# A change to a kernel

A Trainium2 kernel in Tile. Each change is traced through the code before it is run; then its result is given, and at the end why.

## The inputs

From the reference program:

~~~python
D_MODEL = 2048
BATCH = 1
SEQ = 256
DEPTH = 1
BRANCH_WIDTH = 1024
N_BRANCH = 3
A_HEADS = 8
A_KV_HEADS = 2
A_HEAD_DIM = 128
A_WIDTH = A_HEADS * A_HEAD_DIM
IDX_HEADS = 16
IDX_DIM = 64
TOPK_MAX = 256
IDX_SCALE = (IDX_DIM ** -0.5) * (IDX_HEADS ** -0.5)
A_SCALE = A_HEAD_DIM ** -0.5
B_HEADS = 8
B_Q_RANK = 512
B_KV_RANK = 256
B_NOPE = 128
B_ROPE = 64
B_QK_DIM = B_NOPE + B_ROPE
B_V = 128
B_WIDTH = B_HEADS * B_V
B_SCALE = B_QK_DIM ** -0.5
ROPE_THETA = 10000.0
N_MEM = 256
C_HEADS = 4
C_HEAD_DIM = 256
C_WIDTH = C_HEADS * C_HEAD_DIM
C_SCALE = C_HEAD_DIM ** -0.5
REL_BUCKETS = 32
REL_MAX_DIST = 128
Q_BLOCK = 128
EPS = 1e-6
IN_SIZES = (
    A_WIDTH,
    A_KV_HEADS * A_HEAD_DIM,
    A_KV_HEADS * A_HEAD_DIM,
    A_WIDTH,
    IDX_HEADS * IDX_DIM,
    IDX_DIM,
    IDX_HEADS,
    B_Q_RANK,
    B_KV_RANK,
    B_ROPE,
    B_WIDTH,
    C_WIDTH,
    C_WIDTH,
    N_BRANCH * D_MODEL,
)
IN_WIDTH = int(sum(IN_SIZES))
D_HGRN = D_MODEL // 2
CHUNK = 64
def setup_inputs(seed=0):
    out = dict(first_inputs(seed))
    for name, value in second_inputs(seed + 1).items():
        if name != "x":
            out[name + "_2"] = value
    return out
def setup_inputs(seed=0):
    import zlib
    import numpy as np
    out = dict(_drawn_inputs(seed))
    spreads = {}
    factors = {'norm_g': 3.949,
     'mem_norm_g': 8.0,
     'a_q_norm_g': 8.0,
     'a_k_norm_g': 8.0,
     'b_q_lat_norm_g': 8.0,
     'b_kv_lat_norm_g': 8.0,
     'b_q_norm_g': 8.0,
     'b_k_norm_g': 8.0,
     'c_q_norm_g': 8.0,
     'c_k_norm_g': 8.0,
     'hgrn_norm_w_2': 200.0,
     'ffn_norm_w_2': 83.983,
     'final_norm_w_2': 23.709,
     'rel_bias': 2.855,
     'attn_norm_w_2': 8.0}
    for name, (base, spread) in spreads.items():
        noise = np.random.default_rng([zlib.crc32(name.encode()), seed]).standard_normal(out[name].shape)
        drawn = base * np.exp(spread * noise) if base else spread * noise
        out[name] = __import__('jax').numpy.asarray(drawn.astype(out[name].dtype))
    for name, factor in factors.items():
        out[name] = (out[name] * factor).astype(out[name].dtype)
    return out
~~~

## The kernel

This version passes the check below. Parts that the changes do not touch are left out, as marked.

~~~python
import math
from collections import deque
from contextlib import ExitStack
import numpy as np
import concourse.bass as bass
import concourse.tile as tile
from concourse import mybir
F32 = mybir.dt.float32
F32R = mybir.dt.float32r
I32 = mybir.dt.int32
AF = mybir.ActivationFunctionType
ALU = mybir.AluOpType
AX = mybir.AxisListType
P = 128
S = 256
D = 2048
EPS = 1e-6
NEG = 1e30
SENT = float(np.finfo(np.float32).min)
A_SCALE = 128 ** -0.5
B_SCALE = 192 ** -0.5
C_SCALE = 256 ** -0.5
IDX_SCALE = (64 ** -0.5) * (16 ** -0.5)
KG = 2
RAW = 5
LA = 3
NSLOT = 30
WARM = 3
def thresholds():
    return [0 if b == 0 else (b if b <= 16 else math.ceil(16 * 8 ** ((b - 16) / 16) - 1e-9))
            for b in range(32)]
def shape_constants():
    c = {}
    c["k_ident"] = np.eye(P, dtype=np.float32)
    t = np.arange(P)
    tri = np.where(t[None, :] <= t[:, None], 0.0, -1.0).astype(np.float32)
    c["k_causal"] = np.concatenate([tri, np.zeros((P, P), np.float32), tri], 1)
    lev = []
# ... lines 39 to 45 left out
    k5[:, 0] = np.tile(thr, 4)
    for b in range(4):
        k5[32 * b:32 * b + 32, 1 + b] = 1.0
    c["k_bucket"] = k5
    inv = np.float32(1) / np.power(np.float32(10000), np.arange(0, 64, 2, dtype=np.float32) / np.float32(64))
    c["k_freq"] = np.tile(inv.astype(np.float32)[None], (P, 1))
    return c
MARKS = []
NOTES = {}
def note(ins):
    import sys
    f = sys._getframe(2)
    NOTES[ins.ins.name if hasattr(ins, "ins") else ins.name] = f"{f.f_code.co_name}:{f.f_lineno}<{f.f_back.f_code.co_name}:{f.f_back.f_lineno}"
class Slots:
    def __init__(self, pool, n):
        self.pool, self.free, self.of, self.peak, self.n = pool, deque(range(n)), {}, 0, n
    def get(self, shape, dtype, name):
        assert self.free, f"no slot for {name}: " + " ".join(sorted(v[2] for v in self.of.values()))
        i = self.free.popleft()
        t = self.pool.tile([P, 1024], dtype, name=name, tag=f"u{i}")
        n = math.prod(shape[1:])
        assert n <= 1024
        v = t[:, :n]
        if len(shape) == 3:
            v = v.rearrange("p (a b) -> p a b", a=shape[1])
        elif len(shape) == 4:
            v = v.rearrange("p (a b c) -> p a b c", a=shape[1], b=shape[2])
        self.of[id(v)] = (v, i, name)
        self.peak = max(self.peak, self.n - len(self.free))
        return v
    def put(self, *vs):
        for v in vs:
            self.free.append(self.of.pop(id(v))[1])
class Job:
    def __init__(self, name, xk, w, n0, n, evac, ks=None, needs=None, xw=None):
        self.name, self.xk, self.w, self.n0, self.n, self.evac = name, xk, w, n0, n, evac
        self.ks = ks
        self.needs = needs or {}
        self.xw = xw
class Builder:
    def __init__(self, nc, tc, I, out, ctx):
        self.nc, self.tc, self.I, self.out = nc, tc, I, out
        pool = lambda name, bufs, **k: ctx.enter_context(tc.tile_pool(name=name, bufs=bufs, **k))
# ... lines 89 to 92 left out
        self.pw = pool("work", 2)
# ... lines 94 to 96 left out
        self.slots = Slots(pool("slots", 1), NSLOT)
# ... lines 98 to 103 left out
    def cols(ap):
        return math.prod(ap.shape[1:])
    def act(self, out, in_, func=AF.Copy, **k):
        self.debt["a"] += self.cols(out) * 1.04e-3 + 0.2
        self.nc.scalar.activation(out, in_, func, **k)
    def tt(self, out, a, b, op, eng="v"):
        self.debt[eng] += self.cols(out) * (1.04e-3 if eng == "v" else 2.3e-3) + 0.08
        (self.nc.vector if eng == "v" else self.nc.gpsimd).tensor_tensor(out, a, b, op=op)
    def ts(self, out, a, s1, s2=None, op0=ALU.mult, op1=None, eng="v"):
        self.debt[eng] += self.cols(out) * 1.04e-3 + 0.08
        k = {} if op1 is None else {"op1": op1}
        (self.nc.vector if eng == "v" else self.nc.gpsimd).tensor_scalar(out, a, s1, s2, op0=op0, **k)
    def stt(self, out, a, s, b, op0, op1):
        self.debt["v"] += self.cols(out) * 1.04e-3 + 0.08
        self.nc.vector.scalar_tensor_tensor(out, a, s, b, op0=op0, op1=op1)
    def red(self, out, in_, op=ALU.add, negate=None):
        self.debt["v"] += self.cols(in_) * 1.04e-3 + 0.08
        k = {} if negate is None else {"negate": negate}
        self.nc.vector.tensor_reduce(out, in_, axis=AX.X, op=op, **k)
    def copy(self, out, in_, eng="v"):
        if eng == "a":
            self.act(out, in_)
        else:
            self.debt["v"] += self.cols(out) * 1.04e-3 + 0.08
            self.nc.vector.tensor_copy(out, in_)
    def mm(self, out, lhsT, rhs, start=True, stop=True):
        self.debt["p"] += self.cols(rhs) * 1.67e-3
        ins = self.nc.tensor.matmul(out, lhsT, rhs, start=start, stop=stop)
        note(ins)
    def tr(self, out, in_):
        self.debt["p"] += 0.107
        k = in_.shape[0]
        ins = self.nc.tensor.transpose(out, in_, self.ident if k == P else self.ident[:k, :k])
        note(ins)
    def ps(self):
        return self.psp.tile([P, 512], F32, name="sp")
    def work(self, shape, name, dtype=F32, bufs=None):
        if bufs is None and math.prod(shape[1:]) == 512:
            t = self.pw.tile([P, 512], dtype, name=name, tag="t2", bufs=6)
            if len(shape) == 3:
                t = t.rearrange("p (a b) -> p a b", a=shape[1])
            elif len(shape) == 4:
                t = t.rearrange("p (a b c) -> p a b c", a=shape[1], b=shape[2])
            return t
        return self.pw.tile(shape, dtype, name=name, tag=name, **({} if bufs is None else {"bufs": bufs}))
    def const(self, shape, name, dtype=F32):
        return self.pc.tile(shape, dtype, name=name, tag=name)
    def rstd(self, out, ss, width):
        n = self.cols(ss)
        t = self.work([P, 16], "rs_t", bufs=4)[:, :n]
        self.ts(t, ss, 1.0 / width, EPS, ALU.mult, ALU.add)
        self.debt["g"] += 2.0
        self.nc.gpsimd.tensor_tensor(out, t, self.cneg[:, :n], op=ALU.pow)
    def add(self, gen, urgent=False):
        (self.urgent if urgent else self.lanes).append([gen, 0])
    def done(self, ev):
        self.events.add(ev)
    def wait(self, *evs):
        while not all(e in self.events for e in evs):
            yield 1
    def _advance(self, lane):
        if lane[1] > 0:
            lane[1] -= 1
        if lane[1] > 0:
            return True
        try:
            r = next(lane[0])
            lane[1] = r
            return True
        except StopIteration:
            return False
    def side(self, force=False):
        self.urgent = [l for l in self.urgent if self._advance(l)]
        for l in list(self.lanes):
            if not force and max(self.debt["a"], self.debt["v"]) > 1.6:
                break
            if not self._advance(l):
                self.lanes.remove(l)
        for e, s in (("a", 1.5), ("v", 1.4), ("g", 2.6), ("p", 9.0)):
            self.debt[e] = max(0.0, self.debt[e] - s)
    def force(self, ev):
        n = 0
        while ev not in self.events:
            self.side(True)
            n += 1
            assert n < 3000, f"{ev} never comes"
    def drive(self):
# ... lines 191 to 202 left out
        for i in range(n):
            while d < min(n, i + LA + RAW):
# ... lines 205 to 207 left out
                r = self.praw.tile([P, KG, 512], F32, name="raw")[:, :len(ks), :j.n]
# ... lines 209 to 211 left out
            while s < min(n, i + LA + 1):
                j, _, ks, _, _ = chunks[s]
                r = raws.pop(s)
                wh = self.ph.tile([P, KG, 512], F32R, name="wh")[:, :len(ks), :j.n]
                wl = self.pl.tile([P, KG, 512], F32R, name="wl")[:, :len(ks), :j.n]
# ... lines 217 to 223 left out
            if first:
                pts = [self.pacc.tile([P, 512], F32, name="acc")[:, :j.n] for _ in range(2)]
            wh, wl = whs.pop(i)
            for part in range(2):
                for kk, k in enumerate(ks):
                    hi, lo = j.xk(k)
                    for t in range(2):
# ... lines 231 to 236 left out
                        else:
                            nc.tensor.matmul(pts[t], a, wl[:, kk], start=False, stop=last and kk == len(ks) - 1)
            if last:
                j.evac(pts)
            self.side()
    def gen_T(self, src, hi, lo, g=None, ev=None, free=(), nk=4):
        banks = []
        for b in range(nk // 2):
            p = self.ps()
            for jj in range(2):
                for t in range(2):
                    self.tr(p[:, jj * 256 + t * P:jj * 256 + (t + 1) * P], src(t, 2 * b + jj))
            banks.append(p)
        yield 1
        for b, p in enumerate(banks):
            if g is None:
                h, l = hi[:, 2 * b:2 * b + 2, :].rearrange("p a b -> p (a b)"), lo[:, 2 * b:2 * b + 2, :].rearrange("p a b -> p (a b)")
                self.act(h, p)
                self.tt(l, p, h.bitcast(F32), ALU.subtract)
            else:
                for jj in range(2):
                    j = 2 * b + jj
                    self.act(hi[:, j, :], p[:, jj * 256:(jj + 1) * 256], AF.Copy, scale=g(j))
                for jj in range(2):
                    j = 2 * b + jj
                    self.stt(lo[:, j, :], p[:, jj * 256:(jj + 1) * 256], g(j), hi[:, j, :].bitcast(F32), ALU.mult, ALU.subtract)
        if free:
            self.slots.put(*free)
        if ev:
            self.done(ev)
    def evac_scaled(self, dst, rs):
        def f(pts):
            n = pts[0].shape[1]
            self.act(dst[:, 0, :n], pts[0], AF.Copy, scale=rs[:, 0:1])
            self.ts(dst[:, 1, :n], pts[1], rs[:, 1:2])
        return f
    def hilo(self, nk, name):
        hs = [self.slots.get([P, 4, 256], F32R, f"{name}h{i}") for i in range(nk // 4)]
        ls = [self.slots.get([P, 4, 256], F32R, f"{name}l{i}") for i in range(nk // 4)]
        return hs, ls
    @staticmethod
    def xk(hs, ls):
        return lambda k: (hs[k // 4][:, k % 4, :], ls[k // 4][:, k % 4, :])
    def head_ss(self, out, src, groups, width):
        sq = self.work([P, 1024], "sq", bufs=1)[:, :groups * width].rearrange("p (g w) -> p g w", g=groups)
        self.act(sq, src, AF.Square)
        self.red(out, sq)
    def attend(self, rounds):
        st = {}
        def s0(r):
            L = self.ps().rearrange("p (j s) -> p j s", j=2)
            r["logits"](L)
            r["L"] = L
        def s1(r):
            ns, L = r["ns"], r.pop("L")
            src = L[:, :, :ns]
            if r["add"] is not None:
                lg = self.work([P, 2, 256], "lg")[:, :, :ns]
                self.tt(lg, src, r["add"], ALU.add)
                src = lg
            nm = self.work([P, 2], "nm")
            sm = self.work([P, 2], "sm", bufs=4)
            self.red(nm, src, ALU.max, True)
            p = self.work([P, 2, 256], "prob")
            for j in range(2):
                self.act(p[:, j, :ns], src[:, j, :], AF.Exp, bias=nm[:, j:j + 1], accum_out=sm[:, j:j + 1])
            r["P"], r["sm"] = p, sm
        def s2(r):
            p, nst = r.pop("P"), r["ns"] // P
            pt = self.ps().rearrange("p (j b t) -> p j b t", j=2, b=2)
            for j in range(2):
                for b in range(nst):
                    self.tr(pt[:, j, b, :], p[:, j, b * P:(b + 1) * P])
            r["PT"] = pt
        def s3(r):
            pt, nst = r.pop("PT"), r["ns"] // P
            sb = self.work([P, 2, 2, P], "pT")
            self.act(sb[:, :, :nst, :], pt[:, :, :nst, :])
            r["PTs"] = sb
        def s4(r):
            sb, nst, dv = r.pop("PTs"), r["ns"] // P, r["dv"]
            o = self.ps()[:, :2 * dv].rearrange("p (j d) -> p j d", j=2)
            for j in range(2):
                for b in range(nst):
                    self.mm(o[:, j, :], sb[:, j, b, :], r["v"](j, b), start=b == 0, stop=b == nst - 1)
            r["O"] = o
        def s5(r):
            o, dv = r.pop("O"), r["dv"]
            rs = self.work([P, 2], "rsum")
            self.nc.vector.reciprocal(rs, r.pop("sm"))
            self.tt(r["out"], o, rs.unsqueeze(2).to_broadcast([P, 2, dv]), ALU.mult)
        stages = [s0, s1, s2, s3, s4, s5]
        for n in range(len(rounds) + len(stages) - 1):
            for i in reversed(range(len(stages))):
                if 0 <= n - i < len(rounds):
                    stages[i](rounds[n - i])
            yield 1
    def constants(self):
        nc, I = self.nc, self.I
        self.ident = self.const([P, P], "ident")
        nc.scalar.dma_start(self.ident, I["k_ident"])
        self.vr0 = self.slots.get([P, P], F32, "vr0")
        nc.scalar.dma_start(self.vr0[:16], I["mem_norm_g"][0].rearrange("(k p) -> k p", p=P))
        self.cneg = self.const([P, 16], "cneg")
        nc.vector.memset(self.cneg, -0.5)
        self.vT0 = self.const([P, 16], "vT0")
    def constants2(self):
        nc, I = self.nc, self.I
# ... lines 345 to 352 left out
        for n, r in rows:
            src = I[n][0]
            if n == "conv_w_2":
                src = src.rearrange("j (k p) -> (j k) p", p=P)
            else:
                src = src[:r * P].rearrange("(k p) -> k p", p=P)
            nc.gpsimd.dma_start(vr[o:o + r, :], src)
            self.vcol[n] = o
            o += r
# ... lines 362 to 367 left out
        gpe = self.const([P, 2, 64], "gpe")
        for i, n in enumerate(("b_q_norm_g", "b_k_norm_g")):
            nc.gpsimd.dma_start(gpe[:, i, :], I[n][0, 128:192].partition_broadcast(P))
        rel = self.const([P, 2, 8], "rel")
# ... lines 372 to 409 left out
        self.ts(kk, kk, magic, op0=ALU.add)
# ... lines 411 to 458 left out
        dl = self.const([P, 8], "dl")
        self.tt(dl, rel[:, 0, :], rel[:, 1, :], ALU.subtract)
        db = tmp[:, 0:224]
        self.nc.vector.memset(db, 0.0)
# ... lines 463 to 466 left out
        self.copy(self.dbh, db)
        self.tt(self.dbl, db, self.dbh.bitcast(F32), ALU.subtract)
        self.slots.put(tmp, tmi)
        self.done("bucket")
    def warm(self):
        z = self.work([P, 512], "warm")
        self.nc.vector.memset(z, 0.0)
        p = self.ps()
        for _ in range(WARM):
            self.nc.tensor.matmul(p[:, :256], z[:, :P], z[:, :256], start=True, stop=True)
        y = self.work([P, 512], "warm")
        self.act(y[:, :8], z[:, :8], AF.Square)
        p = self.ps()
        self.nc.tensor.transpose(p[:, :16], self.vr0[:16], self.ident[:16, :16])
        self.copy(self.vT0, p[:, :16])
        self.slots.put(self.vr0)
    def gen_in(self, src, name, g0, r, hs, ls, at, every):
        tiles = [self.slots.get([P, 2, 512], F32, f"{name}{c}") for c in range(4)]
        def load(c):
            self.nc.sync.dma_start(tiles[c], src[:, c * 512:(c + 1) * 512].rearrange("(b p) n -> p b n", p=P))
            self.done(f"{name}L{c}")
        if at < 0:
            load(0)
        for c in range(1 if at < 0 else 0, 4):
            self.pre.setdefault(max(at, 0) + every * c, []).append(lambda c=c: load(c))
        yield 0
        ss = self.const([P, 2, 4], f"ss_{name}")
        for c in range(4):
            t = tiles[c]
            yield from self.wait(f"{name}L{c}")
            yield from self.gen_T(lambda b, j: t[:, b, j * P:(j + 1) * P], hs[c], ls[c],
                                  g=lambda j: (self.vT0 if g0 is None else self.vT)[:, (g0 or 0) + 4 * c + j:(g0 or 0) + 4 * c + j + 1], ev=f"{name}T{c}")
            yield 1
            for b in range(2):
                sq = self.work([P, 1024], "sq", bufs=1)[:, :512]
                self.act(sq, t[:, b, :], AF.Square, accum_out=ss[:, b, c:c + 1])
            self.slots.put(t)
        s2 = self.const([P, 2], f"s2_{name}")
        self.red(s2, ss)
        self.rstd(r, s2, D)
        self.done(f"r_{name}")
    def gen_cT(self, blk, tag, g, dst, ev):
        ss = self.work([P, 2, 2], "ss4", bufs=4)
        for t in range(2):
            self.head_ss(ss[:, t, :], blk[:, t, :].rearrange("p (h w) -> p h w", h=2), 2, 256)
            yield 1
        rs = self.work([P, 2, 2], "rs4", bufs=4)
        self.rstd(rs.rearrange("p a b -> p (a b)"), ss.rearrange("p a b -> p (a b)"), 256)
        for t in range(2):
            v = blk[:, t, :].rearrange("p (h w) -> p h w", h=2)
            self.tt(v, v, rs[:, t, :].unsqueeze(2).to_broadcast([P, 2, 256]), ALU.mult, "g")
        yield 3
        banks = []
        for b in range(2):
            p = self.ps()
            for jj in range(2):
                for t in range(2):
                    self.tr(p[:, jj * 256 + t * P:jj * 256 + (t + 1) * P], blk[:, t, (2 * b + jj) * P:(2 * b + jj + 1) * P])
            banks.append(p)
        self.slots.put(blk)
        yield 1
        for b, p in enumerate(banks):
            self.act(dst[:, 2 * b, :], p[:, :256], AF.Copy, scale=g[:, 0:1])
            self.ts(dst[:, 2 * b + 1, :], p[:, 256:], g[:, 1:2])
        self.done(ev)
    def gen_C(self):
        sl = self.slots
# ... lines 534 to 543 left out
        rounds = []
        for b in range(2):
            for t in range(2):
                def logits(L, b=b, t=t):
                    for j in range(2):
                        for d in range(2):
                            self.mm(L[:, j, :], self.cqT[b][:, 2 * j + d, t * P:(t + 1) * P], self.ckT[b][:, 2 * j + d, :], start=d == 0, stop=d == 1)
# ... lines 551 to 556 left out
    def gen_bias(self):
        yield from self.wait("bucket")
        sl = self.slots
        self.bias = [sl.get([P, 8, P], F32, "bias0"), sl.get([P, 4, 256], F32, "bias1a"), sl.get([P, 4, 256], F32, "bias1b")]
        nc = self.nc
        dram = [self.pd.tile([8 * P, P * (i + 1)], F32, name=f"biasd{i}", tag=f"biasd{i}") for i in range(2)]
        def steps(G):
            ns = P * (G // 8 + 1)
            m = sl.get([P, 4, 256], F32R, "stepm")
            for j in range(4):
                g = 4 * G + j
                self.ts(m[:, j, :ns], self.posS[:, :ns], self.ptile[:, g:g + 1], None, ALU.is_le, eng="g")
            return m
# ... lines 570 to 596 left out
        sl = self.slots
# ... lines 598 to 628 left out
        for tt in (1, 0):
# ... lines 630 to 634 left out
            def s0(r):
                p = self.ps().rearrange("p (j s) -> p j s", j=nh)
                for i, h in enumerate(r["h"]):
                    hp, e = h // 2, h % 2
                    self.mm(p[:, i, :], iqT[hp // 4][64 * e:64 * e + 64, hp % 4, tt * P:(tt + 1) * P], ikT[64 * e:64 * e + 64, :ns])
                r["p"] = p
            def s1(r):
                z = self.work([P, 512], "relu")
                self.act(z, r.pop("p").rearrange("p j s -> p (j s)"), AF.Relu)
                r["z"] = z.rearrange("p (j s) -> p j s", j=nh)
            def s2(r):
                z = r.pop("z")
                for i, h in enumerate(r["h"]):
                    self.stt(acc, z[:, i, :], iw[:, tt, h:h + 1], cm if first[0] else acc, ALU.mult, ALU.add)
                    first[0] = False
# ... lines 650 to 657 left out
        for tt in (1, 0):
# ... lines 659 to 681 left out
        banks = []
# ... lines 683 to 696 left out
    def gen_A(self):
        sl = self.slots
# ... lines 699 to 703 left out
        for b in range(2):
# ... lines 705 to 707 left out
            sl.put(self.aq[b])
        yield from self.wait("bias")
        for i, x in enumerate(self.bias):
            ns = P if i == 0 else 256
            nh = 8 if i == 0 else 4
            for h in range(0, nh, 4):
                self.tt(x[:, h:h + 4, :], x[:, h:h + 4, :], self.am[min(i, 1)].unsqueeze(1).to_broadcast([P, 4, ns]), ALU.add, "g")
                yield 0
        self.o["a"] = [sl.get([P, 2, 512], F32, f"oa{b}") for b in range(2)]
        rounds = []
        for b in range(2):
            for t in range(2):
                for q in range(2):
                    def logits(L, b=b, t=t, q=q):
                        ns = P * (t + 1)
                        for j in range(2):
                            h = 2 * q + j
                            self.mm(L[:, j, :ns], qT[b][:, h, t * P:(t + 1) * P], kT[:, b, :ns])
                    rounds.append(dict(logits=logits, ns=P * (t + 1), dv=P,
                                       add=self.bias[0][:, 4 * b + 2 * q:4 * b + 2 * q + 2, :] if t == 0 else self.bias[1 + b][:, 2 * q:2 * q + 2, :],
                                       v=lambda j, st, b=b: self.akav[:, st, 256 + b * P:256 + (b + 1) * P],
                                       out=self.o["a"][b][:, t, 2 * q * P:(2 * q + 2) * P].rearrange("p (j d) -> p j d", j=2)))
        yield from self.attend(rounds)
        sl.put(*qT, kT, self.ctile, self.akav, *self.bias)
        self.done("o_a")
    def gen_lat(self):
        sl = self.slots
# ... lines 735 to 738 left out
        yield from self.gen_T(lambda t, j: mA[:, t, 80 + j * P:80 + (j + 1) * P] if j < 3 else mB[:, t, :P],
                              self.lqh, self.lql, g=lambda j: self.vT[:, gl + j:gl + j + 1], ev="latq")
        yield from self.gen_T(lambda t, j: mB[:, t, (1 + j) * P:(2 + j) * P], self.lkh, self.lkl,
                              g=lambda j: self.vT[:, gk + j:gk + j + 1], ev="latk", nk=2)
        sq = self.const([P, 2, 2], "sslat")
        skv = self.const([P, 2], "sskv")
        self.skpe = self.const([P, 2], "skpe")
        for t in range(2):
            def sqr(src, acc):
                w = self.work([P, 1024], "sq", bufs=1)[:, :src.shape[1]]
                self.act(w, src, AF.Square, accum_out=acc)
            sqr(mA[:, t, 80:464], sq[:, t, 0:1])
            sqr(mB[:, t, 0:128], sq[:, t, 1:2])
            sqr(mB[:, t, 128:384], skv[:, t:t + 1])
            sqr(mB[:, t, 384:448], self.skpe[:, t:t + 1])
        s1 = self.const([P, 2], "sq1")
        self.red(s1, sq)
        self.rstd(self.rq, s1, 512)
        self.rstd(self.rkv, skv, 256)
# ... lines 758 to 770 left out
    def gen_B(self):
        sl = self.slots
# ... lines 773 to 777 left out
        ct, sw = self.rope["q"]
        bc = lambda a, h: a.unsqueeze(2).to_broadcast([P, 2, h, a.shape[-1]])
        for b in range(4):
            yield from self.wait(f"uq{b}")
            x = self.uq[b].rearrange("p t (h w) -> p t h w", h=2)
            ss = self.work([P, 2, 4], "ss8", bufs=4)[:, 0, :]
            rs = self.work([P, 2, 4], "rs8", bufs=4)[:, 0, :]
            self.head_ss(ss, x.rearrange("p t h w -> p (t h) w"), 4, 192)
            self.rstd(rs, ss, 192)
# ... lines 787 to 837 left out
        rounds = []
        for b in range(4):
            for t in range(2):
                def logits(L, b=b, t=t):
                    ns = P * (t + 1)
                    for j in range(2):
                        h = 2 * (b % 2) + j
                        self.mm(L[:, j, :ns], qTn[b // 2][:, h, t * P:(t + 1) * P], kTn[b // 2][:, h, :ns], True, False)
                        self.mm(L[:, j, :ns], qTp[j][:, b, t * P:(t + 1) * P], kTp[:, b, :ns], False, True)
# ... lines 847 to 852 left out
    def block1(self):
        nc, I, sl = self.nc, self.I, self.slots
# ... lines 855 to 868 left out
        def start():
            yield from gmem
            yield from self.wait("vT")
            yield from gx
        self.add(start(), urgent=True)
# ... lines 874 to 876 left out
        jobs = self.jobs
        def block(store, ev, shape, rs, need=None):
            def evac(pts):
                if need:
                    self.force(need)
                t = sl.get(shape, F32, ev)
                store.append(t)
                self.evac_scaled(t, rs)(pts)
                self.done(ev)
            return evac
# ... lines 887 to 891 left out
                def e3(pts, e=e):
                    e(pts)
                    sl.put(*memh, *meml)
# ... lines 895 to 903 left out
        def e_mA(pts):
            self.mA = sl.get([P, 2, 464], F32, "mA")
            self.evac_scaled(self.mA, self.r1)(pts)
            self.done("ikw")
        def e_mB(pts):
            self.mB = sl.get([P, 2, 448], F32, "mB")
            self.evac_scaled(self.mB, self.r1)(pts)
            self.done("mB")
            self.lqh, self.lql = (sl.get([P, 4, 256], F32R, n) for n in ("lqh", "lql"))
            self.lkh, self.lkl = (sl.get([P, 2, 256], F32R, n) for n in ("lkh", "lkl"))
            self.add(self.gen_lat(), urgent=True)
        jobs.append(Job("mA", xk, w_in, 3584, 464, e_mA, k16))
        jobs.append(Job("mB", xk, w_in, 4048, 448, e_mB, k16))
        def e_ak(pts):
            self.akav = sl.get([P, 2, 512], F32, "akav")
            self.evac_scaled(self.akav, self.r1)(pts)
            self.done("akav")
# ... lines 921 to 934 left out
                def later():
                    yield 2
                    yield from self.gen_T(lambda t, j: o[:, t, j * P:(j + 1) * P], h, l, ev=f"u{n}{b}", free=(o,))
# ... lines 938 to 941 left out
        def g_evac(cb, n):
            def evac(pts):
                s = sl.get([P, 2, 512], F32, "sg")
                for t in range(2):
                    self.act(s[:, t, :], pts[t], AF.Sigmoid, scale=self.r1[:, t:t + 1])
                gate[cb, n] = s
                if cb == 3 and n == 2:
                    sl.put(*xh, *xl)
            return evac
        def y_evac(cb, n):
            def evac(pts):
# ... lines 953 to 959 left out
                    else:
                        y = self.work([P, 512], "yt")
                        self.tt(y, pts[t], s[:, t, :], ALU.mult)
                        self.tt(m[:, t, :], m[:, t, :], y, ALU.add, "g" if not (cb == 3 and n == 2) else "v")
                sl.put(s)
                if n == 2:
                    h, l = sl.get([P, 4, 256], F32R, f"mgh{cb}"), sl.get([P, 4, 256], F32R, f"mgl{cb}")
                    mT[cb] = (h, l)
                    def later():
                        yield 1
                        yield from self.gen_T(lambda t, j: m[:, t, j * P:(j + 1) * P], h, l, ev=f"mT{cb}", free=(m,))
                    self.add(later(), urgent=True)
                if cb == 3:
                    for b in range(2):
                        sl.put(*uT.pop(("cab"[n], b)))
            return evac
        mT = {}
        def latent_jobs():
            self.uq, self.kv = [], []
# ... lines 979 to 983 left out
                    def e4(pts, e=e):
                        e(pts)
                        sl.put(self.lqh, self.lql)
# ... lines 987 to 990 left out
            for b in range(4):
                e = block(self.kv, f"ukv{b}", [P, 2, 512], self.rkv, "lat")
                if b == 3:
                    def e5(pts, e=e):
                        e(pts)
                        sl.put(self.lkh, self.lkl)
# ... lines 997 to 999 left out
                jobs.append(Job(f"ukv{b}", lk, I["w_b_ukv"][0], b * 512, 512, e_, list(range(2)), {0: ["latk"]}))
        for i, nm in enumerate("cab"):
            n = "abc".index(nm)
            if nm == "a":
                latent_jobs()
            off = {"c": 6544, "a": 1536, "b": 4496}[nm]
            for b in range(2):
                jobs.append(Job(f"z{nm}{b}", xk, w_in, off + b * 512, 512, z_evac(nm, b), k16))
            for cb in range(4):
                jobs.append(Job(f"g{cb}{n}", xk, w_in, 7568 + n * 2048 + cb * 512, 512, g_evac(cb, i), k16))
                jobs.append(Job(f"y{cb}{n}", lambda k, nm=nm: (uT[nm, k // 4][0][:, k % 4, :], uT[nm, k // 4][1][:, k % 4, :]),
                                I["w_branch"][0, n], cb * 512, 512, y_evac(cb, i), list(range(8)),
                                {0: [f"u{nm}0"], 2: [f"u{nm}1"]} if cb == 0 else None))
        self.x1 = []
        self.h2 = []
# ... lines 1015 to 1017 left out
            def evac(pts):
                xr = sl.get([P, 2, 512], F32, "xres")
                nc.sync.dma_start(xr, I["x"][0][:, cb * 512:(cb + 1) * 512].rearrange("(b p) n -> p b n", p=P))
                x1 = sl.get([P, 2, 512], F32, f"x1{cb}")
                self.x1.append(x1)
                for t in range(2):
                    self.tt(x1[:, t, :], pts[t], xr[:, t, :], ALU.add)
                sl.put(xr)
                self.x_next(x1, cb, ssp, self.r2, self.h2, lambda j: self.vT[:, 16 + 4 * cb + j:17 + 4 * cb + j], "h2")
                if cb == 3:
                    for v in mT.values():
                        sl.put(*v)
            return evac
        for cb in range(4):
            jobs.append(Job(f"wo{cb}", lambda k: (mT[k // 4][0][:, k % 4, :], mT[k // 4][1][:, k % 4, :]), I["w_out"][0], cb * 512, 512, o_evac(cb),
                            k16, {2 * c: [f"mT{c}"] for c in range(4)} if cb == 0 else None))
    def x_next(self, x, cb, ssp, r, store, g, name):
        sl = self.slots
        h, l = sl.get([P, 4, 256], F32R, f"{name}h{cb}"), sl.get([P, 4, 256], F32R, f"{name}l{cb}")
        store.append((h, l))
        def later():
            yield 1
            yield from self.gen_T(lambda t, j: x[:, t, j * P:(j + 1) * P], h, l, g=g, ev=f"{name}{cb}")
            for t in range(2):
                sq = self.work([P, 1024], "sq", bufs=1)[:, :512]
                self.act(sq, x[:, t, :], AF.Square, accum_out=ssp[:, t, cb:cb + 1])
            if cb == 3:
                yield 1
                s2 = self.const([P, 2], f"s2{name}")
                self.red(s2, ssp)
                self.rstd(r, s2, D)
                self.done(f"r_{name}")
        self.add(later(), urgent=True)
    def gen_hgrn(self, hf):
        sl = self.slots
        arr = {}
        banks = []
        for nm in "fb":
            yield from self.wait(f"hz{nm}{hf}")
            yield 1
            z = self.hz[hf][nm]
            nf, nk = sl.get([P, 4, 256], F32, f"nf{nm}{hf}"), sl.get([P, 4, 256], F32, f"nk{nm}{hf}")
            arr[nm] = (nf, nk)
            for b in range(2):
                p = self.ps()
                for jj in range(2):
                    for t in range(2):
                        self.tr(p[:, jj * 256 + t * P:jj * 256 + (t + 1) * P], z[:, t, (2 * b + jj) * P:(2 * b + jj + 1) * P])
                yield 1
                mn, mx, e = self.work([P, 512], "hmn"), self.work([P, 512], "hmx"), self.work([P, 512], "he")
                self.ts(mn, p, 0.0, None, ALU.min)
                self.ts(mx, p, 0.0, None, ALU.max)
                self.tt(e, mn, mx, ALU.subtract, "g")
                self.act(e, e, AF.Exp)
                self.act(e, e, AF.Ln, bias=1.0)
                fl = lambda a: a[:, 2 * b:2 * b + 2, :].rearrange("p a b -> p (a b)")
                self.tt(fl(nf), e, mn, ALU.subtract, "g")
                self.tt(fl(nk), e, mx, ALU.add, "g")
            sl.put(z)
        yield from self.wait(f"hzq{hf}")
        yield 1
        z = self.hz[hf]["q"]
        q = sl.get([P, 4, 256], F32, f"q{hf}")
        for b in range(2):
            p = self.ps()
            for jj in range(2):
                for t in range(2):
                    self.tr(p[:, jj * 256 + t * P:jj * 256 + (t + 1) * P], z[:, t, (2 * b + jj) * P:(2 * b + jj + 1) * P])
            yield 1
            self.copy(q[:, 2 * b:2 * b + 2, :].rearrange("p a b -> p (a b)"), p, "a" if b else "v")
        sl.put(z)
        (PfX, RKf), (RbX, PKb) = arr["f"], arr["b"]
        Q, K = sl.get([P, 4, 256], F32, f"hQ{hf}"), sl.get([P, 4, 256], F32, f"hK{hf}")
        sc = sl.get([P, 2, 4, P], F32, f"hsc{hf}")
        if hf == 0:
            self.levels = sl.get([P, 7, P], I32, "levels")
            self.nc.gpsimd.dma_start(self.levels, self.I["k_levels"])
        flat = lambda a: a.rearrange("p h t -> p (h t)")
        self.act(flat(K), flat(RKf), AF.Exp, scale=-1.0)
        self.act(flat(Q), flat(PKb), AF.Exp, scale=-1.0)
        self.tt(flat(K), flat(K), flat(Q), ALU.add)
        yield 2
        def scores(q_):
            out = []
            for t in range(2):
                p = self.ps().rearrange("p (h t) -> p h t", h=4)
                for h in range(4):
                    self.mm(p[:, h, :], K[:, h, t * P:(t + 1) * P], q_[:, h, t * P:(t + 1) * P])
                out.append(p)
            return out
# ... lines 1108 to 1112 left out
        for li in range(8):
# ... lines 1114 to 1116 left out
            nb = 4 * 256 // (2 * m)
            self.act(vQ[:, :, 0, :], vRb[:, :, 0, :], AF.Exp, scale=-1.0)
            self.act(vQ[:, :, 1, :], vPf[:, :, 1, :], AF.Exp, scale=-1.0)
            self.tt(flat(Q), flat(Q), flat(q), ALU.mult)
            self.act(vK[:, :, 0, :], vRK[:, :, 0, :], AF.Exp, scale=-1.0)
            self.act(vK[:, :, 1, :], vPK[:, :, 1, :], AF.Exp, scale=-1.0)
            if li < 7:
                bc = lambda a: a.to_broadcast([P, nb, m])
# ... lines 1125 to 1175 left out
        sl = self.slots
# ... lines 1177 to 1180 left out
        banks = []
# ... lines 1182 to 1204 left out
        banks = []
# ... lines 1206 to 1221 left out
        nc, I, sl, jobs = self.nc, self.I, self.slots, self.jobs
# ... lines 1223 to 1227 left out
        self.hv, self.ho, self.cu, self.cb, self.mixT = {}, {}, {}, {}, {}
# ... lines 1229 to 1253 left out
        def u_evac(hf):
            def evac(pts):
                c = cc.pop(hf)
                for t in range(2):
                    self.stt(c[:, t, :], pts[t], self.r2[:, t:t + 1], c[:, t, :], ALU.mult, ALU.mult)
                self.cu[hf] = c
                self.done(f"cu{hf}")
                self.mixT[2 + hf] = (sl.get([P, 4, 256], F32R, f"mixh{2 + hf}"), sl.get([P, 4, 256], F32R, f"mixl{2 + hf}"))
                self.add(self.gen_conv(hf), urgent=True)
            return evac
# ... lines 1264 to 1274 left out
                def later():
                    yield 1
                    yield from self.gen_T(lambda t, j: o[:, t, j * P:(j + 1) * P], h, l, g=lambda j: self.vT[:, c + j:c + j + 1],
                                          ev=f"mix{hf}", free=(o,))
# ... lines 1279 to 1285 left out
        for hf in range(2):
            for kind, off in (("f", 1024), ("b", 2048), ("q", 0), ("v", 3072)):
                seq.append((f"p{kind}{hf}", off + hf * 512, p_evac(kind, hf)))
        for hf in range(2):
            seq += [(f"pc{hf}", 6144 + hf * 512, p_evac("c", hf)), (f"ph{hf}", 7168 + hf * 512, u_evac(hf)),
                    (f"pb{hf}", 5120 + hf * 512, p_evac("g", hf))]
        for hf in range(2):
# ... lines 1293 to 1299 left out
        def o_evac(cb):
            def evac(pts):
                x = self.x1[cb]
                for t in range(2):
                    self.tt(x[:, t, :], pts[t], x[:, t, :], ALU.add)
                c = self.vcol["ffn_norm_w_2"] + 4 * cb
                self.x_next(x, cb, ssp, self.r3, self.h3, lambda j: self.vT[:, c + j:c + j + 1], "h3")
                if cb == 3:
                    for v in mixT.values():
                        sl.put(*v)
            return evac
        ks = list(range(8, 16)) + list(range(8))
        for cb in range(4):
            jobs.append(Job(f"w2{cb}", lambda k: (mixT[k // 4][0][:, k % 4, :], mixT[k // 4][1][:, k % 4, :]), I["w_out_2"][0], cb * 512, 512, o_evac(cb),
                            ks, {0: ["mix2"], 2: ["mix3"], 4: ["mix0"], 6: ["mix1"]} if cb == 0 else None))
    def gen_hgrn_w(self, hf):
        if hf == 1:
            yield from self.wait("ho0")
        yield from self.gen_hgrn(hf)
    def ffn(self):
        nc, I, sl, jobs = self.nc, self.I, self.slots, self.jobs
# ... lines 1321 to 1327 left out
        def g_evac(j):
            def evac(pts):
                if j == 0:
                    self.force("r_h3")
                s = sl.get([P, 2, 512], F32, "sg")
                for t in range(2):
                    self.act(s[:, t, :], pts[t], AF.Silu, scale=self.r3[:, t:t + 1])
                sg[j] = s
            return evac
# ... lines 1337 to 1343 left out
                def later():
                    yield 1
                    yield from self.gen_T(lambda t, k: s[:, t, k * P:(k + 1) * P], h, l, ev=f"aT{j}", free=(s,))
# ... lines 1347 to 1351 left out
        def d_evac(half, cb):
            def evac(pts):
                x = self.x1[cb]
                if half == 1 and cb == 0:
                    for i in range(2):
                        g = sl.get([P, 1024], F32, f"gf{i}")
                        nc.gpsimd.dma_start(g, I["final_norm_w_2"][i * 1024:(i + 1) * 1024].partition_broadcast(P))
                        self.gf.append(g)
                for t in range(2):
                    self.tt(x[:, t, :], pts[t], x[:, t, :], ALU.add)
                    if half == 1:
                        sq = self.work([P, 1024], "sq", bufs=1)[:, :512]
                        self.act(sq, x[:, t, :], AF.Square, accum_out=self.ssf[:, t, cb:cb + 1])
                if half == 1 and cb < 3:
                    g = self.gf[cb // 2][:, (cb % 2) * 512:(cb % 2) * 512 + 512]
                    for t in range(2):
                        self.tt(x[:, t, :], x[:, t, :], g, ALU.mult, "g")
                if half == 0 and cb == 3:
                    for v in aT.values():
                        sl.put(*v)
                    aT.clear()
            return evac
        ak = lambda k: (aT[k // 4][0][:, k % 4, :], aT[k // 4][1][:, k % 4, :])
        for half, js in enumerate((range(6), range(6, 11))):
            for j in js:
                jobs.append(Job(f"fg{j}", xk, wg, j * 512, 512, g_evac(j), k16, {2 * c: [f"h3{c}"] for c in range(4)} if j == 0 else None))
                jobs.append(Job(f"fu{j}", xk, wg, 5632 + j * 512, 512, u_evac(j), k16))
            ks = list(range(4 * js[0], 4 * js[-1] + 4))
            for cb in range(4):
                jobs.append(Job(f"fd{half}{cb}", ak, wd, cb * 512, 512, d_evac(half, cb), ks,
                                {2 * i: [f"aT{j}"] for i, j in enumerate(js)} if cb == 0 else None))
    def finish(self):
        nc = self.nc
# ... lines 1385 to 1389 left out
        for cb in (3, 0, 1, 2):
            x = self.x1[cb]
            for t in range(2):
# ... lines 1393 to 1396 left out
                else:
                    self.ts(x[:, t, :], x[:, t, :], r[:, t:t + 1])
                (nc.sync if t else nc.scalar).dma_start(out[t * P:(t + 1) * P, cb * 512:(cb + 1) * 512], x[:, t, :])
def build(nc, tc, I, out):
# ... lines 1401 to 1412 left out
_INS = ["x", "mem", "positions", "rel_bias", "norm_g", "mem_norm_g", "w_in", "a_q_norm_g", "a_k_norm_g",
# ... lines 1414 to 1416 left out
_OUT = (1, 256, 2048)
def kernel(**inputs):
# ... lines 1419 to 1421 left out
    arrays, I = {}, {}
# ... lines 1423 to 1426 left out
    for key, a in arrays.items():
        ap = nc.dram_tensor(key, a.shape, mybir.dt.from_np(a.dtype), kind="ExternalInput").ap()
        name = key[3:-5]
        I[name] = ap
        if name.endswith("gate_up_2") or name.endswith("down_2"):
            I[name[:-2]] = ap
    out = nc.dram_tensor("out_0_dram", _OUT, F32, kind="ExternalOutput").ap()
# ... lines 1434 to 1438 left out
~~~

## The check

Each version is built for the chip and then run in the instruction-level simulator with its race detector on. The run must end, and the outputs must be finite and agree with the reference within bounds. A version can fail by a data race, a semaphore race, a deadlock, NaN or inf, wrong values, a read of memory that it has not written, or a refusal by the build. The simulator fills memory that was never written with NaN and refuses most reads of bytes that still belong to an earlier tile. Tile gives a tile its slot at its first write; tiles of one tag take their slots in the order in which the code first writes them, while other ready work may be reordered; a deadlock over slots is found when the kernel is built.

## Change 1, to the kernel above

~~~diff
--- before.py
+++ after.py
@@ -26,6 +26,7 @@
 LA = 3
 NSLOT = 30
 WARM = 3
+T2 = 7
 def thresholds():
     return [0 if b == 0 else (b if b <= 16 else math.ceil(16 * 8 ** ((b - 16) / 16) - 1e-9))
             for b in range(32)]
@@ -139,7 +140,7 @@
         return self.psp.tile([P, 512], F32, name="sp")
     def work(self, shape, name, dtype=F32, bufs=None):
         if bufs is None and math.prod(shape[1:]) == 512:
-            t = self.pw.tile([P, 512], dtype, name=name, tag="t2", bufs=6)
+            t = self.pw.tile([P, 512], dtype, name=name, tag="t2", bufs=T2)
             if len(shape) == 3:
                 t = t.rearrange("p (a b) -> p a b", a=shape[1])
             elif len(shape) == 4:
@@ -326,10 +327,11 @@
             self.nc.vector.reciprocal(rs, r.pop("sm"))
             self.tt(r["out"], o, rs.unsqueeze(2).to_broadcast([P, 2, dv]), ALU.mult)
         stages = [s0, s1, s2, s3, s4, s5]
-        for n in range(len(rounds) + len(stages) - 1):
+        at = [0, 1, 3, 4, 5, 6]
+        for n in range(len(rounds) + at[-1]):
             for i in reversed(range(len(stages))):
-                if 0 <= n - i < len(rounds):
-                    stages[i](rounds[n - i])
+                if 0 <= n - at[i] < len(rounds):
+                    stages[i](rounds[n - at[i]])
             yield 1
     def constants(self):
         nc, I = self.nc, self.I
@@ -966,7 +968,7 @@
                     h, l = sl.get([P, 4, 256], F32R, f"mgh{cb}"), sl.get([P, 4, 256], F32R, f"mgl{cb}")
                     mT[cb] = (h, l)
                     def later():
-                        yield 1
+                        yield 1 if cb == 3 else 2
                         yield from self.gen_T(lambda t, j: m[:, t, j * P:(j + 1) * P], h, l, ev=f"mT{cb}", free=(m,))
                     self.add(later(), urgent=True)
                 if cb == 3:
@@ -1051,29 +1053,42 @@
     def gen_hgrn(self, hf):
         sl = self.slots
         arr = {}
-        banks = []
-        for nm in "fb":
+        fl2 = lambda a, b: a[:, 2 * b:2 * b + 2, :].rearrange("p a b -> p (a b)")
+        Q, K = sl.get([P, 4, 256], F32, f"hQ{hf}"), sl.get([P, 4, 256], F32, f"hK{hf}")
+        for nm, e in (("f", Q), ("b", K)):
             yield from self.wait(f"hz{nm}{hf}")
             yield 1
             z = self.hz[hf][nm]
             nf, nk = sl.get([P, 4, 256], F32, f"nf{nm}{hf}"), sl.get([P, 4, 256], F32, f"nk{nm}{hf}")
             arr[nm] = (nf, nk)
+            banks = []
             for b in range(2):
                 p = self.ps()
                 for jj in range(2):
                     for t in range(2):
                         self.tr(p[:, jj * 256 + t * P:jj * 256 + (t + 1) * P], z[:, t, (2 * b + jj) * P:(2 * b + jj + 1) * P])
-                yield 1
-                mn, mx, e = self.work([P, 512], "hmn"), self.work([P, 512], "hmx"), self.work([P, 512], "he")
-                self.ts(mn, p, 0.0, None, ALU.min)
-                self.ts(mx, p, 0.0, None, ALU.max)
-                self.tt(e, mn, mx, ALU.subtract, "g")
-                self.act(e, e, AF.Exp)
-                self.act(e, e, AF.Ln, bias=1.0)
-                fl = lambda a: a[:, 2 * b:2 * b + 2, :].rearrange("p a b -> p (a b)")
-                self.tt(fl(nf), e, mn, ALU.subtract, "g")
-                self.tt(fl(nk), e, mx, ALU.add, "g")
+                banks.append(p)
             sl.put(z)
+            yield 1
+            for b, p in enumerate(banks):
+                self.ts(fl2(nf, b), p, 0.0, None, ALU.min)
+                self.ts(fl2(nk, b), p, 0.0, None, ALU.max)
+            for b in range(2):
+                self.tt(fl2(e, b), fl2(nf, b), fl2(nk, b), ALU.subtract, "g")
+            yield 1
+        yield 1
+        flat = lambda a: a.rearrange("p h t -> p (h t)")
+        self.act(flat(Q), flat(Q), AF.Exp)
+        yield 1
+        self.act(flat(K), flat(K), AF.Exp)
+        self.act(flat(Q), flat(Q), AF.Ln, bias=1.0)
+        yield 1
+        self.act(flat(K), flat(K), AF.Ln, bias=1.0)
+        for nm, e in (("f", Q), ("b", K)):
+            nf, nk = arr[nm]
+            self.tt(flat(nf), flat(e), flat(nf), ALU.subtract, "g")
+            self.tt(flat(nk), flat(e), flat(nk), ALU.add, "g" if nm == "f" else "v")
+            yield 1
         yield from self.wait(f"hzq{hf}")
         yield 1
         z = self.hz[hf]["q"]
@@ -1087,12 +1102,10 @@
             self.copy(q[:, 2 * b:2 * b + 2, :].rearrange("p a b -> p (a b)"), p, "a" if b else "v")
         sl.put(z)
         (PfX, RKf), (RbX, PKb) = arr["f"], arr["b"]
-        Q, K = sl.get([P, 4, 256], F32, f"hQ{hf}"), sl.get([P, 4, 256], F32, f"hK{hf}")
         sc = sl.get([P, 2, 4, P], F32, f"hsc{hf}")
         if hf == 0:
             self.levels = sl.get([P, 7, P], I32, "levels")
             self.nc.gpsimd.dma_start(self.levels, self.I["k_levels"])
-        flat = lambda a: a.rearrange("p h t -> p (h t)")
         self.act(flat(K), flat(RKf), AF.Exp, scale=-1.0)
         self.act(flat(Q), flat(PKb), AF.Exp, scale=-1.0)
         self.tt(flat(K), flat(K), flat(Q), ALU.add)
~~~

### Trace

1. Hunks in order.
 - A constant `T2 = 7`.
 - `work`: tag "t2" (every 512-column work tile) goes from 6 to 7 buffers.
 - `attend`: stage offsets 0..5 become `at = [0, 1, 3, 4, 5, 6]`. This touches the lifetimes of "prob" (in "t2") and of "sm" (4 buffers).
 - `y_evac`: the delay in `later` becomes 2 unless `cb == 3`.
 - `gen_hgrn`, first half: slots hQ and hK are taken first. "hmn", "hmx" and "he" disappear. Two PSUM banks are filled before either is read, and Exp, Ln, subtract and add run on whole 1024-column slots.
 - `gen_hgrn`, second part: the old `sl.get` of Q and K and the old `flat` are removed.

2. Loop bounds in `attend`. With 8 rounds, n runs 0..13. The last s5 has n - 6 = 7 at n = 13, and s0 at n = 0 takes round 0. At n = 2 round 0 runs nothing, because no offset is 2; s2 comes at n = 3. Each round passes every stage once, in order, and each `r.pop` follows its set: L at 0 then 1, P at 1 then 3, PT at 3 then 4, PTs at 4 then 5, O at 5 then 6, sm at 1 then 6. No key is missed.

3. Does "t2" run out? At step n the code order is s5(n-6), s4(n-5), s3(n-4), s2(n-3), s1(n-1), s0(n). At a step's end the live tiles are prob of rounds n-1 and n-2, plus pT of round n-4: three, where the old offsets left two. Within s1 the live set is that pT, prob(n-2), lg and the new prob: four. One pipeline therefore fits in 7. Between prob(n-1) and its read at step n+2 the code first-writes pT, lg, prob and pT: four tiles, so even strict rotation over 7 is enough. Two pipelines side by side reach 3 + 4 = 7, which is exactly the number of buffers; the old figure was 2 + 3 = 5 of 6. `gen_index` can hold one "relu" tile across a yield, but `gen_A` uses `self.am` before its own rounds. Which generators overlap is decided partly in omitted lines and cannot be tallied further here. The printed lines show no count above 7.

4. Does "sm" run out? The old offsets kept it from step n to n+4: s5(n-5) freed one before s1(n-1) wrote, so four were live, equal to `bufs=4`. Now s5(n-6) frees, rounds n-5..n-2 are still live (four), and s1(n-1) asks for a fifth. In code order the fifth first write precedes the reciprocal of round n-5, which is one step later. This count does exceed the constant, so it needs following.

5. Is step 4 a cycle? The blocked instruction is the first Exp of round n-1, waiting for sm(n-5). Its last reader is `self.nc.vector.reciprocal(rs, r.pop("sm"))` of round n-5. That instruction reads only sm(n-5), complete since step n-4, and writes an "rsum" tile. "rsum" has 2 buffers, and rsum(n-7) is released by a multiply whose code precedes the Exp. The reciprocal depends on neither Exp(n-1) nor any "prob", "pT" or "sp" tile of a later round. Ready work may be reordered, so VectorE can take the reciprocal early, sm(n-5) is released, and the Exp proceeds. The shortage costs time and forms no cycle. The early rsum(n-5) then waits for O(n-5), produced by s4(n-5), which precedes s1(n-1) in code and does not need it.

6. PSUM in `attend`. L, PT and O each still live one step, so the count per pipeline is unchanged. Only the distance between s1 and s2 grew, and prob sits in SBUF.

7. `y_evac`. `yield 1 if cb == 3 else 2` parses as a yield of the conditional. `cb`, `m`, `h` and `l` belong to one `y_evac` call, so there is no late binding. The event `mT{cb}` still fires after `gen_T`, and the "wo" jobs name it in `needs`. Slot m is held a side step longer for cb 0..2; the slot total there rests on omitted lines.

8. `gen_hgrn` values, pass "f". For b = 0, 1 four transposes fill each bank; nf gets min(p, 0) and nk gets max(p, 0) through VectorE, one PSUM input each. GpSimd writes Q = nf - nk, SBUF only. Both halves are written before `self.act(flat(Q), flat(Q), AF.Exp)`. Ln with bias 1.0 follows, then nf = Q - nf and nk = Q + nk: old `e - mn` and `e + mx`. Pass "b" uses K the same way. The final loop zips ("f", Q) and ("b", K) with `arr`, so no mix-up exists. In-place operands coincide exactly, without a shifted overlap.

9. Q and K afterwards. `self.act(flat(K), flat(RKf), AF.Exp, scale=-1.0)` overwrites K after its reads by the "b" adds, and Q likewise; both are tracked tiles, so Tile orders the write after the reads. `flat` is defined before its first use, and omitted later lines can still see it.

10. Is `sl.put(z)` too early, since it now precedes the evacuation? z is read only by the transposes, all issued above it. The evacuation reads PSUM. The slot's next tile waits for the release of z, which depends on those transposes.

11. Two "sp" banks held across `yield 1`. Another lane may ask for banks meanwhile, but the readers are min and max on VectorE into nf and nk, slots whose earlier owners were put after their last access. They need no later PSUM tile, so the banks likely drain. `gen_T` holds two in the same manner.

12. Slot count. Q and K are taken earlier, at the start of the generator. Later both versions hold nf and nk twice, q, Q, K and sc, nine with levels for half 0, while this early phase holds fewer. For half 1, `gen_hgrn_w` waits for "ho0" before calling. Five more yields lengthen the hold; the other owners at that moment are in omitted lines.

13. Space. "t2" grows by 2 KiB per partition; growth is small and the pool list is omitted, so no total can be formed.

14. Weighing. The arithmetic is preserved and Tile orders every reuse. The riskiest new access is the fifth "sm" tile against four buffers, closed by the reciprocal, which depends on nothing that the blocked Exp produces. Residual risk lies in slot or "t2" exhaustion through overlapping generators. The forecast is a pass.

Verdict before the run: it passes the check (chance of passing: 70 in 100).

### Result

The version deadlocked.

~~~text
DeadlockException: Deadlock detected!
Tile bqp0_4713 (needed by I-4715, InstMemset from kernel.py::778) is waiting for a slot of tag 'u12' of pool 'slots' (bufs=1); all of that tag's slots are held by bias0_1122.
Tile raw_4146 (needed by I-4147, InstDMACopy from kernel.py::210) is waiting for a slot of tag 'raw' (without tag= or offset=, a tile's tag is its name) of pool 'raw' (bufs=5); all of that tag's slots are held by raw_3963, raw_3994, raw_4026, raw_4060, raw_4102.
Tile sm_4094 (needed by I-4097, InstActivation from kernel.py::109) is waiting for a slot of tag 'sm' (without tag= or offset=, a tile's tag is its name) of pool 'work' (bufs=4); all of that tag's slots are held by sm_3955, sm_3986, sm_4018, sm_4052.
Tile sp_4130 (needed by I-4131, InstMatmult from kernel.py::137) is waiting for a slot of tag 'sp' (without tag= or offset=, a tile's tag is its name) of pool 'side' (bufs=4); all of that tag's slots are held by sp_4081, sp_4086, sp_4099, sp_4125.
If the tiles on a line above must be live at the same time, raise bufs= for their tag or give some of them another tag.
  line 1447, in kernel: with tile.TileContext(nc) as tc:
~~~

## Trying a fix

Step 4 found this fault, and step 5 wrongly dismissed it: sm_4094, needed by I-4097, is the fifth "sm" tile, and sm_3955, sm_3986, sm_4018 and sm_4052 fill bufs=4. The new `at` offsets set it off; "sm" must have five buffers.

~~~diff
--- before.py
+++ after.py
@@ -297,5 +297,5 @@
                 src = lg
             nm = self.work([P, 2], "nm")
-            sm = self.work([P, 2], "sm", bufs=4)
+            sm = self.work([P, 2], "sm", bufs=5)
             self.red(nm, src, ALU.max, True)
             p = self.work([P, 2, 256], "prob")
~~~

At s1 of step n, rounds n-5 to n-2 hold four sums and round n-1 takes the fifth; round n-6 was released earlier in code order. Five therefore suffices for one pipeline. The old four were already full with one, so overlapping pipelines are unlikely. The added two columns are a small space risk. A shortage of "sp" banks, from the two held in `gen_hgrn`, could still be hidden. A pass is likelier. Chance of passing: 82 in 100.

The patched version passed the check.

The run confirms that five "sm" buffers are enough here, with the other hunks of the change in place. Whether pipelines overlap is decided partly in lines left out, so the pass does not prove the try's guess that they do not. It does not show that each of those hunks is needed, `T2 = 7` among them. The patched version was not run on a chip. The patch cures the fault for the check, adds no ordering and keeps the stretched offsets; its price is one more small buffer.

## Why change 1 failed

A first write needs a free buffer of its tag, and a release coded later is not sure to be brought ahead of it; the message and the code show that here it was not. Before the change, s5(n-5) was coded before s1(n-1), so the oldest sum was released first and four buffers sufficed.

On a chip. The build stops while the instructions are being ordered, so no program exists and nothing reaches a chip.

The trace in hindsight. Step 5 is false: it dismissed step 4's correct count with "VectorE can take the reciprocal early", on data dependence alone. That ready work may be reordered is a permission; it does not promise that a later release overtakes earlier blocked work on the engines.

The printed code showed the danger. `drive` calls `self.side()` once per chunk, so chunk work lies between s1 of round 4 and s5 of round 0, likely sharing engines with the pipeline; its instructions are partly in omitted lines. The old order also left exactly four sums for four buffers, with no spare for a longer life.

Step 14 repeats the error by calling the fifth tile closed. Step 3's count for "t2" within one pipeline and step 6's for PSUM agree with the code. The patched version passes with only the "sm" count changed, so neither needed a further change.

To carry over. When stage offsets in a software pipeline are stretched, recount every tile that lives across the stretched stages in code order. If a first write needs one buffer more than the tag has and the release is coded later, do not rely on reordering to rescue it where the engines' order is fixed, as `manual_schedule` does.
